# A change to a kernel

A Trainium2 kernel in raw Bass. Each change is traced through the code before it is run; then its result is given, and at the end why.

## The inputs

From the reference program:

~~~python
D_MODEL = 1024
BATCH = 1
SEQ = 512
DEPTH = 1
DEC_BATCH = 1
DEC_SEQ = 2048
PAST_LEN = 128
N_MEM = 256
BRANCH_W = 512
N_BRANCH = 3
EPS = 1e-6
GLA_HEADS = 4
GLA_DK = 64
GLA_DV = 128
GLA_RANK = 16
GLA_TAU = 16.0
GLA_CHUNK = 64
GLA_Q = GLA_HEADS * GLA_DK
GLA_V = GLA_HEADS * GLA_DV
DIFF_HEADS = 4
DIFF_HD = 64
DIFF_DV = 2 * DIFF_HD
DIFF_QK = DIFF_HEADS * 2 * DIFF_HD
DIFF_V = DIFF_HEADS * DIFF_DV
Q_BLOCK = 128
CROSS_HEADS = 4
CROSS_HD = 128
CROSS_Q = CROSS_HEADS * CROSS_HD
SPLITS = (GLA_Q, GLA_Q, GLA_V, 2 * GLA_RANK, BRANCH_W,
          DIFF_QK, DIFF_QK, DIFF_V, BRANCH_W,
          CROSS_Q, BRANCH_W, N_BRANCH * D_MODEL)
IN_COLS = GLA_Q * 2 + GLA_V + 2 * GLA_RANK + BRANCH_W + DIFF_QK * 2 + DIFF_V + BRANCH_W + CROSS_Q + BRANCH_W + N_BRANCH * D_MODEL
kernel_name = "hybrid_gla_diffattn_memxattn_encoder"
_drawn_inputs = setup_inputs
def setup_inputs(seed: int = 0) -> dict:
    key = jax.random.key(seed)
    ks = jax.random.split(key, 17)
    f32 = jnp.float32
    nrm = lambda k, s: jax.random.normal(k, s, f32)
    return {
        "x_prompt": nrm(ks[0], (BATCH, SEQ, D_MODEL)),
        "x_sample": nrm(ks[1], (DEC_BATCH, DEC_SEQ, D_MODEL)),
        "mem_prompt": nrm(ks[2], (BATCH, N_MEM, D_MODEL)),
        "mem_sample": nrm(ks[3], (DEC_BATCH, N_MEM, D_MODEL)),
        "norm_g": 1.0 + 0.02 * nrm(ks[4], (DEPTH, D_MODEL)),
        "w_in": nrm(ks[5], (DEPTH, D_MODEL, IN_COLS)) * D_MODEL ** -0.5,
        "gla_gate_w2": nrm(ks[6], (DEPTH, 2, GLA_RANK, GLA_Q)) * GLA_RANK ** -0.5,
        "gla_gate_b": 0.1 * nrm(ks[7], (DEPTH, 2, GLA_Q)),
        "gla_norm_g": 1.0 + 0.02 * nrm(ks[8], (DEPTH, GLA_DV)),
        "diff_lambda": 0.1 * nrm(ks[9], (DEPTH, 4, DIFF_HD)),
        "diff_norm_g": 1.0 + 0.02 * nrm(ks[10], (DEPTH, DIFF_DV)),
        "mem_norm_g": 1.0 + 0.02 * nrm(ks[11], (DEPTH, D_MODEL)),
        "w_mem_kv": nrm(ks[12], (DEPTH, D_MODEL, 2 * CROSS_Q)) * D_MODEL ** -0.5,
        "w_branch": nrm(ks[13], (DEPTH, N_BRANCH, BRANCH_W, D_MODEL)) * BRANCH_W ** -0.5,
        "w_out": nrm(ks[14], (DEPTH, D_MODEL, D_MODEL)) * D_MODEL ** -0.5,
        "final_norm_g": 1.0 + 0.02 * nrm(ks[15], (D_MODEL,)),
    }
def setup_inputs(seed=0):
    import zlib
    import numpy as np
    out = dict(_drawn_inputs(seed))
    spreads = {}
    factors = {'norm_g': 3.57,
     'gla_gate_b': 4.502,
     'gla_norm_g': 8.0,
     'diff_lambda': 8.0,
     'diff_norm_g': 8.0,
     'mem_norm_g': 8.0,
     'final_norm_g': 2.859}
    for name, (base, spread) in spreads.items():
        noise = np.random.default_rng([zlib.crc32(name.encode()), seed]).standard_normal(out[name].shape)
        drawn = base * np.exp(spread * noise) if base else spread * noise
        out[name] = __import__('jax').numpy.asarray(drawn.astype(out[name].dtype))
    for name, factor in factors.items():
        out[name] = (out[name] * factor).astype(out[name].dtype)
    return out
~~~

## The kernel

This version passes the check below. Parts that the changes do not touch are left out, as marked.

~~~python
import concourse.bass as bass
from concourse import mybir
from contextlib import ExitStack
from dataclasses import dataclass
import numpy as np
FP32 = mybir.dt.float32
FP32R = mybir.dt.float32r
I32 = mybir.dt.int32
ALU = mybir.AluOpType
ACT = mybir.ActivationFunctionType
AXX = mybir.AxisListType.X
P = 128
D = 1024
KT = D // P
SEQS = (512, 2048)
TOK = sum(SEQS)
N_MEM = 256
# ... lines 18 to 24 left out
GV = 128
# ... lines 26 to 41 left out
BACKWARD_CHUNKS = [LAST_CHUNK - 1, LAST_CHUNK - 2, LAST_CHUNK, *range(LAST_CHUNK - 2)]
FORWARD_UNITS = [(c, n) for c in FORWARD_CHUNKS for n in [*range(H), *range(Z_BLOCKS, N_ZG)]]
BACKWARD_UNITS = [(c, n) for c in BACKWARD_CHUNKS for n in range(H, Z_BLOCKS)]
class Mem:
    def __init__(self, nc, ctx, phase):
        self.nc, self.ctx, self.phase = nc, ctx, phase
# ... lines 48 to 53 stand in the diff
        s = self.nc.alloc_semaphore(f"{self.phase}_{name}")
        self.allocated.append(s)
        return s
    def block(self, used, last=False, shared=None):
        def clear():
            used.extend(self.allocated)
# ... lines 60 to 63 left out
        if shared is not None:
# ... lines 65 to 78 left out
class Early:
# ... lines 80 to 90 left out
    def load_w(self, sp, which, w_zg, units):
        for u, (_, n) in enumerate(units[:self.RAW]):
# ... lines 93 to 96 left out
    def split_decay(self, dve, raw, pick):
# ... lines 98 to 101 left out
        step(dve.tensor_tensor(raw, raw, whole, ALU.subtract))
# ... lines 103 to 107 left out
class Ahead:
    HD, KC, TMAX = 64, 512, max(SEQS)
    KS = TMAX // KC
    def __init__(self, nc, ctx, featT, featT_lo, alibi_dram):
        m = Mem(nc, ctx, "ahead")
        self.table = m.sb("table", [P, 2 * self.TMAX - P], side="right")
        self.k = m.sb("k", [P, self.KS, 2, self.KC], FP32R, side="right")
        self.q_high = m.sb("q_high", [P, 2, 2, CH], FP32R, side="right")
        self.q_low = m.sb("q_low", [P, 2, 2, CH], FP32R, side="right")
# ... lines 117 to 119 left out
        self.featT, self.featT_lo, self.alibi = featT, featT_lo, alibi_dram[:, ALIBI_MID - (self.TMAX - P):ALIBI_MID + self.TMAX]
        self.near = slice(self.TMAX - SEQS[0], self.TMAX - P + SEQS[0])
    def zero(self, pool):
        pool.memset(self.q_low[self.HD:, :, :, :].bitcast(FP32), 0.0).then_inc(self.zeroed, 1)
    def load_k(self, sp, s, h, cols):
        HD = self.HD
# ... lines 126 to 128 left out
    def load_q(self, sp, b, h, tok):
        HD = self.HD
# ... lines 131 to 151 left out
    for _ in range(3):
# ... lines 153 to 158 left out
    for _ in range(3):
# ... lines 160 to 162 left out
def product3(pe, out, a_hi, a_lo, b_hi, b_lo, first, last):
    pe.matmul(out, a_hi, b_hi, start=first, stop=False)
    pe.matmul(out, a_hi, b_lo, start=False, stop=False)
    return pe.matmul(out, a_lo, b_hi, start=False, stop=last)
def phase_project(nc, used, h, early, w_zg, w2, w2_pick, ident, x_all, gains, ident_dram, w_stream, w_narrow, w_values, w_mem, w_mem_values, hT_hi, hT_lo, featT, featT_lo, narrowT, values,
                  memkT, mem_v):
    with ExitStack() as ctx:
        m = Mem(nc, ctx, "proj")
        HD = 64
        BANKS, TT, COLS, SLOTS, OUTS, NC = 4, CH // P, W // P, 2, 3, TOK // CH
        STREAM, MEMC, RAW, NR = N_FEAT, TOK // CH, Early.RAW, 2 * RANK
        units = []
# ... lines 175 to 180 left out
        first_unit = [min(u for u, x in enumerate(units) if x[1] == c) for c in range(NC + 1)] + [len(units)]
# ... lines 182 to 186 left out
        stream_units = [u for u, x in enumerate(units) if x[0] == "stream"]
        stream_pieces = [n for n, x in enumerate(pieces) if x[0] == "stream"]
        piece_of = {u: n for u, n in zip(stream_units, stream_pieces)}
        order_of = {n: i for i, n in enumerate(stream_pieces)}
        split_at = {}
        for n, x in enumerate(pieces):
# ... lines 193 to 232 left out
        def in_parts(u):
            kind, c, i, _ = units[u]
            return kind == "stream" and c < MEMC and DQ_BLOCK <= i < CQ_BLOCK
        part_units = [u for u in range(len(units)) if in_parts(u)]
        narrow_units = [u for u, x in enumerate(units) if x[0] == "narrow"]
# ... lines 238 to 297 left out
        def _(act):
# ... lines 299 to 326 left out
            def evacuate(u):
                kind, c, i, t = units[u]
                act.wait_ge(unit_done, u + 1)
                if u >= OUTS:
# ... lines 331 to 333 left out
                    if in_parts(u - OUTS):
                        act.wait_ge(low_out, part_units.index(u - OUTS) + 1)
                if in_parts(u):
                    scale = HD ** -0.5 / SLOPES[i - DQ_BLOCK] if i < DK_BLOCK else 1.0
                    act.activation(out[:, u % OUTS].bitcast(FP32R), acc[:, u % BANKS], ACT.Copy, scale=scale).then_inc(evacuated, 1)
                elif kind == "narrow":
                    act.activation(out[0:NR, u % OUTS], acc[NR:2 * NR, u % BANKS], ACT.Copy).then_inc(gate_steps, 1)
                    act.wait_ge(gate_steps, 3 * c + 2)
                    act.activation(out[0:NR, u % OUTS].bitcast(FP32R), acc[0:NR, u % BANKS], ACT.Copy).then_inc(evacuated, 1)
                else:
                    act.activation(out[:, u % OUTS], acc[:, u % BANKS], ACT.Copy).then_inc(evacuated, 1)
# ... lines 345 to 360 left out
            def high_resident(n):
                act.wait_ge(raw_in[n % RAW], 16 * (n // RAW + 1))
                act.activation(split_into(n)[0], raw_of(n), ACT.Copy).then_inc(hi_resident, 1)
# ... lines 364 to 392 left out
            for b in range(2):
                act.wait_ge(low_stored[b], 16 * (len(part_units) // 2))
            act.wait_ge(gate_stored, 32 * NC)
        @block.vector
        def _(dve):
# ... lines 398 to 427 left out
            def low_part(u):
# ... lines 429 to 433 left out
                dve.scalar_tensor_tensor(out_lo[:, n % 2], acc[:, u % BANKS], scale, out[:, u % OUTS], ALU.mult, ALU.subtract).then_inc(low_out, 1)
            def gate_parts(u):
# ... lines 436 to 440 left out
                dve.tensor_tensor(out[NR:2 * NR, s], near, out[0:NR, s], ALU.subtract).then_inc(gate_steps, 1)
# ... lines 442 to 465 left out
        def _(pool):
            for n in range(len(pieces)):
# ... lines 468 to 472 left out
                pool.tensor_tensor(lo, raw_of(n), hi, ALU.subtract).then_inc(lo_split, 1)
        @block.tensor
        def _(pe):
# ... lines 476 to 498 left out
            def product(u):
                kind, c, i, t = units[u]
                b = c % 2
                if u >= BANKS:
                    pe.wait_ge(evacuated, u - BANKS + 1)
                    if in_parts(u - BANKS):
                        pe.wait_ge(low_out, part_units.index(u - BANKS) + 1)
# ... lines 506 to 549 left out
N_TYPES = len(LEVELS) + 2
# ... lines 551 to 571 left out
class Dense:
# ... lines 573 to 576 left out
        self.units, self.count, self.buffers, self.targets, self.silu = units, len(units), H_BUFFERS, targets, silu
# ... lines 578 to 601 left out
    def load_h(self, sp, index, pieces):
        hT_hi, hT_lo, _, _ = self.dram
        c, b = self.chunks[index], index % self.buffers
        cols = slice(c * CH, (c + 1) * CH)
        if index >= self.buffers and 0 in pieces:
            sp.wait_ge(self.unit_done, self.first_of[index - self.buffers + 1])
# ... lines 608 to 619 left out
        c, n, _ = self.place(u)
# ... lines 621 to 623 left out
        for index in range(self.held, self.buffers):
# ... lines 625 to 629 left out
        for index in range(self.buffers, len(self.chunks)):
# ... lines 631 to 636 left out
    def high(self, act, u):
# ... lines 638 to 643 left out
        act.activation(self.w_hi[:, s], self.raw[:, u % self.RAW], ACT.Copy).then_inc(self.hi_split, 1)
    def evacuate(self, act, u):
# ... lines 646 to 650 left out
        else:
            act.activation(self.out[:, u % self.OUTS], self.acc[:, u % self.banks], ACT.Copy).then_inc(self.evacuated, 1)
# ... lines 653 to 662 left out
    def low(self, pool, u):
        s = u % self.WEIGHTS
        pool.wait_ge(self.hi_split, u + 1)
        pool.tensor_tensor(self.w_lo[:, s], self.raw[:, u % self.RAW], self.w_hi[:, s], ALU.subtract).then_inc(self.lo_split, 1)
    def products(self, pe, slot):
        self.products_until(pe, self.targets[slot])
    def products_until(self, pe, count):
        high = 2 * KT
        while self.emitted < count:
# ... lines 672 to 676 left out
            c, n, index = self.place(u)
# ... lines 678 to 699 left out
def phase_gla_forward(nc, used, h, early, ident, featT, narrowT, w2, v_dram, sums_dram, picked_dram, diag_dram,
                      o_dram, qb_dram, kb_dram, decb_dram, hT_hi, hT_lo, w_zg, zg, project_stores):
    with ExitStack() as ctx:
        m = Mem(nc, ctx, "glaf")
        S, PAIRS, NL = 2, H // 2, len(LEVELS)
# ... lines 705 to 741 left out
        t_ps = otd_ps[:, 0, PAIRS * GV:].rearrange("p (a s) -> p a s", a=PAIRS)
# ... lines 743 to 745 left out
        qk_in, v_in = (m.sems(n, S) for n in ("qk_in", "v_in"))
# ... lines 747 to 782 left out
        def _(sp):
            def load_tile(j):
# ... lines 785 to 788 left out
                sp.dma_start(v[:, b].rearrange("p h v -> p (h v)"), v_dram[tok, :]).then_inc(v_in[b], 16)
# ... lines 790 to 811 left out
        def _(pe):
# ... lines 813 to 842 left out
            for j in range(N):
# ... lines 844 to 876 left out
                pe.wait_ge(v_in[b], 16 * (j // S + 1))
# ... lines 878 to 894 left out
        def _(act):
# ... lines 896 to 921 left out
            def take_keys(j, d):
# ... lines 923 to 928 left out
                act.activation(k_tok[:, d].rearrange("p a s -> p (a s)"), t_ps.rearrange("p a s -> p (a s)"), ACT.Copy).then_inc(k_ready, 1)
# ... lines 930 to 933 left out
            act.activation(sums[:, :, :], sums_raw, ACT.Copy).then_inc(sums_ready, 1)
            dense.copies(act, FIRST_PRODUCTS)
            for j in range(N):
# ... lines 937 to 948 left out
                act.activation(dec[:, :], X[:, 1, :, INTER, 0], ACT.Copy).then_inc(dec_ready, 1)
# ... lines 950 to 967 left out
                act.activation(o[:, b].rearrange("p (a z v) -> p z a v", z=2, v=GV),
                               o_ps.rearrange("p z (a v) -> p z a v", v=GV), ACT.Copy).then_inc(o_ready, 1)
# ... lines 970 to 974 left out
        def _(dve):
            def decays(j):
# ... lines 977 to 983 left out
                dve.tensor_tensor(L_lo[:, b], L[:, :, :, :], L_hi[:, b], ALU.subtract).then_inc(L_steps, 1)
# ... lines 985 to 998 left out
            def mix(j, d, a):
                b, shape = j % S, [P, N_TYPES - 1, P]
# ... lines 1001 to 1006 left out
                dve.tensor_tensor(Q[:, d, a], X[:, d, a, 1:N_TYPES],
                                  qk[:, b, a].unsqueeze(1).broadcast_to(shape), ALU.mult).then_inc(mixed, 1)
            for j in range(N):
# ... lines 1010 to 1038 left out
                for d in range(2):
                    for n in range(NL):
# ... lines 1041 to 1043 left out
                        shape = [P, H, P // 2 // half, half]
# ... lines 1045 to 1066 left out
def phase_gla_backward(nc, used, shared, h, early, ahead, ident, v_dram, o_dram, qb_dram, kb_dram, decb_dram, gain_dram, item_hi, item_lo, hT_hi, hT_lo, w_zg, zg, o_stored, back_stored, zg_stores, dead):
    with ExitStack() as ctx:
        m = Mem(nc, ctx, "glab")
        S, L, PAIRS = 2, 3, H // 2
# ... lines 1071 to 1091 left out
        t_ps = m.ps("t_ps", [P, S, H, P])
# ... lines 1093 to 1111 left out
        for semaphore, _ in late:
# ... lines 1113 to 1115 left out
        def group_of(n):
            return sum(n >= first for first in FIRSTS) - 1
# ... lines 1118 to 1175 left out
        def _(pe):
            def turn(n):
# ... lines 1178 to 1180 left out
                for h in range(H):
                    done = pe.transpose(t_ps[:, n % S, h], normed_o[:, n % S, h], ident[:, :])
# ... lines 1183 to 1205 left out
        def _(dve):
# ... lines 1207 to 1210 left out
            def item(n):
# ... lines 1212 to 1216 left out
                dve.tensor_tensor(prod[:, b], t_ps[:, b], z[:, b], ALU.mult).then_inc(gated, 1)
                dve.wait_ge(out_high, n + 1)
                dve.tensor_tensor(out_lo[:, b], prod[:, b], out_hi[:, b], ALU.subtract).then_inc(out_ready, 1)
            for n in range(N):
# ... lines 1221 to 1247 left out
                var, tmp = (t_ps[:, n % S, 0, i * H:(i + 1) * H] for i in range(2))
# ... lines 1249 to 1260 left out
        def _(act):
# ... lines 1262 to 1269 left out
            def take(n):
# ... lines 1271 to 1274 left out
                act.activation(out_hi[:, b].rearrange("p h t -> p (h t)"), prod[:, b].rearrange("p h t -> p (h t)"), ACT.Copy).then_inc(out_high, 1)
# ... lines 1276 to 1290 left out
class DiffEnd:
# ... lines 1292 to 1294 left out
    dve_turn: object
# ... lines 1296 to 1301 left out
    values_done: object
    units: int
    aT_ready: object
    turned: object
    y_ready: object
    outT_ready: object
    stores: list
def phase_diff(nc, used, shared, ahead, front, ident, v_dram, lambda_dram, gain_dram, zg, item_hi, item_lo, gla):
    with ExitStack() as ctx:
        m = Mem(nc, ctx, "diff")
# ... lines 1312 to 1317 stand in the diff
        NG = len(groups)
        TURNS = NG * G
        units = [heads[n][1] // KC for n, _ in groups]
        chunks_before = [G * sum(units[:i]) for i in range(NG + 1)]
        KS = TMAX // KC
# ... lines 1323 to 1330 stand in the diff
        sq = m.sb("sq", [P, G * P])
        y = m.sb("y", [P, G * P])
        z = m.sb("z", [P, 2, G * P])
        out_hi, out_lo = (m.sb(f"out_{s}", [P, 2, G * P], FP32R) for s in ("hi", "lo"))
        ones = m.sb("ones", [P, P])
        gain = m.sb("gain", [P, 1])
        lam_products = m.sb("lam_products", [P, 2, HD])
        lam = m.sb("lam", [P, 6])
        mx = m.sb("mx", [P, SLOTS, 2, TMAX // KC])
        neg_max = m.sb("neg_max", [P, SLOTS, 2])
        sums = m.sb("sums", [P, 4, G, 2])
# ... lines 1342 to 1347 stand in the diff
        n_ps = m.ps("n_ps", [P, G * P])
        lam_sem, gain_in = (m.sem(n) for n in ("lam_sem", "gain_in"))
        k_in, q_in, table_in = ahead.k_in, ahead.q_in, ahead.table_in
        m.allocated += ahead.semaphores
        v_in = m.sems("v_in", 2)
# ... lines 1353 to 1357 left out
        max_ready = m.sem("max_ready")
        p_ready = m.sem("p_ready")
        ratio_steps = m.sem("ratio_steps")
        near_done = m.sem("near_done")
        far_scaled = m.sem("far_scaled")
# ... lines 1363 to 1368 stand in the diff
        squares_summed = m.sem("squares_summed")
        norm_steps = m.sem("norm_steps")
        spread = m.sem("spread")
        z_in = m.sems("z_in", 2)
        y_ready = m.sem("y_ready")
# ... lines 1374 to 1380 left out
        class Turn:
            def __init__(self, t):
                self.n, self.live = t, t < TURNS
                self.g = t // G
                self.slot, self.j = t % SLOTS, t % G
                if self.live:
                    self.head, self.t0 = groups[self.g]
                    self.first, self.T, self.h = heads[self.head]
                    self.tile = (self.t0 - self.first) // P + self.j
                    self.units = self.T // KC
                    self.c0 = chunks_before[self.g] + self.j * self.units
                    self.opens_group = self.j == 0
                    self.opens_head = self.opens_group and self.g == first_group[self.head]
        class Old:
            def __init__(self, t):
                self.g, self.quarter = (t - LAG) // G, (t - LAG) % G
                self.head = groups[self.g][0]
                self.nk = heads[self.head][1] // P
                self.units = units[self.g]
                self.k0 = chunks_before[self.g] + self.quarter * self.units
        def old_of(t):
            return Old(t) if LAG <= t < TURNS + LAG else None
        def closing(t):
            g = (t - LAG) // G - 1
# ... lines 1405 to 1410 stand in the diff
            for half, dram in ((out_hi, item_hi), (out_lo, item_lo)):
                sp.dma_start(dram[H + heads[head][2], :, t0:t0 + CH], half[:, g % 2].bitcast(FP32)).then_inc(stored[g % 2], 16)
        @block.sync
        def _(sp):
            def load_k(n):
                head, c = keys[n]
                first, T, h = heads[head]
                s, cols = n % KS, slice(first + c * KC, first + (c + 1) * KC)
                if n >= KS:
                    old, oc = keys[n - KS]
                    sp.wait_ge(scores_done, chunks_before[first_group[old + 1]] - heads[old][1] // KC + oc + 1)
                ahead.load_k(sp, s, h, cols)
            def load_q(g):
                head, t0 = groups[g]
                b, h = g % 2, heads[head][2]
# ... lines 1426 to 1428 left out
            def load_v(head):
                first, T, h = heads[head]
                b = head % 2
                if head >= 2:
                    sp.wait_ge(values_done, chunks_before[first_group[head - 1]])
                sp.dma_start(v[:, b, 0:T // P], v_dram[first:first + T, h * P:(h + 1) * P].rearrange("(n p) v -> p n v", p=P)).then_inc(v_in[b], 16)
            def load_z(g):
                head, t0 = groups[g]
                if g >= 2:
                    sp.wait_ge(gated, g - 1)
                sp.dma_start(z[:, g % 2], zg[H + heads[head][2], :, t0:t0 + CH]).then_inc(z_in[g % 2], 16)
# ... lines 1440 to 1454 left out
            for g in range(NG):
                head = groups[g][0]
# ... lines 1457 to 1461 left out
                for n in range(1, len(heads)):
                    if g == first_group[n - 1] + (n > 1):
                        load_v(n)
                if g + 1 == first_group[head + 1]:
                    for n in range(KS, len(keys)):
                        if keys[n][0] == head + 1:
# ... lines 1468 to 1472 left out
            combined(TURNS - 2)
            front.load_memory(sp, 0)
            combined(TURNS - 1)
# ... lines 1476 to 1478 left out
            combined(TURNS)
# ... lines 1480 to 1482 left out
        def pool_turn(pool, t):
            def far(o):
                half = slice(o.T // 2, o.T)
# ... lines 1486 to 1494 left out
            def low_output(g):
                pool.wait_ge(out_high, g + 1)
                pool.tensor_tensor(out_lo[:, g % 2], y[:, :], out_hi[:, g % 2], ALU.subtract).then_inc(out_ready, 1)
            if 1 <= t <= TURNS:
                far(Turn(t - 1))
            if closing(t - 2) is not None:
# ... lines 1501 to 1508 left out
        def pe_turn(pe, t):
            def scores(n, c):
                chunk = n.c0 + c
                key, b = keys.index((n.head, c)), n.g % 2
# ... lines 1513 to 1525 left out
            def transposes(o, c):
                unit = o.k0 + c
                kt = o.quarter * o.units + c
                if o.quarter == 0 and c == 0:
                    pe.wait_ge(near_done, G * (o.g + 1))
                if 2 * kt >= o.nk - 1:
# ... lines 1532 to 1537 stand in the diff
            def values(o, c):
                unit = o.k0 + c
                kt = o.quarter * o.units + c
                if kt == 0:
                    if o.g == first_group[o.head]:
# ... lines 1543 to 1548 stand in the diff
                    pe.wait_ge(ones_ready, 1)
                pe.wait_ge(sq_ready, g + 1)
                pe.wait_ge(y_ready, g)
                for j in range(G):
                    done = pe.matmul(n_ps[:, j:j + 1], sq[:, j * P:(j + 1) * P], ones[:, 0:1], start=True, stop=True)
                done.then_inc(squares_summed, 1)
            def spread_scale(g):
                pe.wait_ge(norm_steps, (g + 1) * NORM_STEPS)
                for j in range(G):
                    done = pe.transpose(n_ps[:, j * P:(j + 1) * P], stat[:, 2, j:j + 1].broadcast_to([P, P]), ident[:, :])
                done.then_inc(spread, 1)
            n, o, g = Turn(t), old_of(t), closing(t)
            ku = o.units if o else 0
            nu = n.units if n.live else 0
            opens = ku and o.quarter == 0
            if opens:
                for c in range(min(2, nu)):
                    scores(n, c)
            for c in range(2):
                if c < ku:
                    transposes(o, c)
                if c < nu and not opens:
                    scores(n, c)
            if closing(t - 1) is not None:
                spread_scale(closing(t - 1))
            if g is not None:
                sum_squares(g)
            for c in range(max(ku, nu - 2)):
# ... lines 1577 to 1580 left out
                if c + 2 < nu:
# ... lines 1582 to 1585 left out
            pe.wait_ge(ahead.zeroed, 1)
            for t in range(OWN):
                pe_turn(pe, t)
        def evacuate(act, t, c):
            unit = old_of(t).k0 + c
# ... lines 1591 to 1597 stand in the diff
                if o.g >= 4:
                    act.wait_ge(norm_steps, (o.g - 3) * NORM_STEPS)
                act.activation(p[:, o.slot, i, 0:o.T], p[:, o.slot, i, 0:o.T], ACT.Exp, bias=neg_max[:, o.slot, i:i + 1],
                               accum_out=sums[:, o.g % 4, o.j, i:i + 1]).then_inc(p_ready, 1)
            def take_output(g):
                act.wait_ge(values_done, chunks_before[g + 1])
                act.wait_ge(y_ready, g)
                act.activation(outT[:, :], oT_ps[:, :], ACT.Copy).then_inc(outT_ready, 1)
# ... lines 1606 to 1608 left out
            def high_output(g):
# ... lines 1610 to 1612 left out
                act.activation(out_hi[:, g % 2], y[:, :], ACT.Copy).then_inc(out_high, 1)
            o, e, g = old_of(t), Turn(t - 1) if 1 <= t <= TURNS else None, closing(t)
            if g is not None:
# ... lines 1616 to 1621 left out
            if ku > 1:
                evacuate(act, t, 1)
            if e:
                exponentials(e, 1)
            for c in range(2, ku):
# ... lines 1627 to 1632 stand in the diff
            act.wait_ge(lam_steps, 2)
            act.activation(lam[:, 2:4], lam[:, 0:2], ACT.Exp).then_inc(lam_exp, 1)
            for t in range(OWN):
                act_turn(act, t)
        def dve_turn(dve, t):
            def mixing_weight():
# ... lines 1639 to 1643 left out
                step(dve.tensor_tensor(lam[:, 4:5], lam[:, 3:4], lam[:, 2:3], ALU.subtract))
                step(dve.tensor_scalar(lam[:, 5:6], lam[:, 4:5], 1.0, -LAMBDA_INIT, ALU.mult, ALU.add))
            def bias_max(n, c):
                if n.n == 0 and c == 0:
                    dve.wait_ge(table_in, 16)
                if n.opens_head and n.j == 0 and c == 0 and n.T == TMAX:
# ... lines 1650 to 1654 left out
                start = TMAX - P - n.tile * P + c * KC
                for i in range(2):
                    dve.tensor_tensor_reduce(out=p[:, n.slot, i, c * KC:(c + 1) * KC], in0=s_ps[:, (n.c0 + c) % 2, i],
                                             in1=table[:, start:start + KC], scale=SLOPES[n.h], scalar=-3.0e38, op0=ALU.add, op1=ALU.max,
# ... lines 1659 to 1664 left out
            def combine(o):
                near = slice(0, o.T // 2)
# ... lines 1667 to 1680 left out
            def normalise(g):
# ... lines 1682 to 1686 left out
                var, tmp = (n_ps[:, i * G:(i + 1) * G] for i in range(1, 3))
                step(dve.scalar_tensor_tensor(var, n_ps[:, 0:G], 1.0 / P, stat[:, 0], ALU.mult, ALU.add))
                rsqrt_by_psum(step, dve, stat[:, 2], var, tmp)
            def scale_output(g):
# ... lines 1691 to 1693 left out
                    dve.tensor_scalar(gain[:, :], gain[:, :], 1.0 - LAMBDA_INIT, None, ALU.mult).then_inc(gain_ready, 1)
                    dve.wait_ge(gain_ready, 1)
                if g:
                    dve.wait_ge(out_ready, g)
                dve.scalar_tensor_tensor(y[:, :], outT[:, :], gain[:, 0:1], n_ps[:, :], ALU.mult, ALU.mult).then_inc(y_ready, 1)
# ... lines 1699 to 1708 stand in the diff
                    scale_output(closing(t - 1))
            if nu < 2 and closing(t) is not None:
# ... lines 1711 to 1722 stand in the diff
            for t in range(OWN):
                dve_turn(dve, t)
        return DiffEnd(OWN, pe_turn, act_turn, dve_turn, pool_turn, evacuate, store, NG, 2 * chunks_before[NG], biased, values_done, chunks_before[NG], aT_ready, turned,
                       y_ready, outT_ready, [(stored[b], NG // 2 * 32) for b in range(2)])
class Front:
    def __init__(self, nc, ctx, featT, kT_dram, v_dram, zg):
# ... lines 1729 to 1733 left out
        self.kT_in, self.v_in, self.q_in, self.z_in = (m.sems(n, 2) for n in ("kT_in", "v_in", "q_in", "z_in"))
# ... lines 1735 to 1740 left out
    def load_memory(self, sp, g):
        rows_of = slice(g * N_MEM, (g + 1) * N_MEM)
        sp.dma_start(self.kT[:, g], self.kT_dram[:, :, rows_of].rearrange("h p s -> p h s")).then_inc(self.kT_in[g], 16)
        sp.dma_start(self.v[:, g], self.v_dram[rows_of, :].rearrange("(n p) v -> p n v", p=P)).then_inc(self.v_in[g], 16)
@dataclass
class CrossEnd:
# ... lines 1747 to 1752 left out
    values_done: object
# ... lines 1754 to 1757 left out
def phase_cross(nc, used, shared, front, ident, items, item_hi, item_lo, diff):
    with ExitStack() as ctx:
        m = Mem(nc, ctx, "cross")
        HD, MT, SLOTS, LAG = P, N_MEM // P, 4, 3
        SCALE = HD ** -0.5
        N, TT, NC = TOK // P, CH // P, TOK // CH
        BEHIND = LAG + TT + 1
        kT, v, q, z = front.kT, front.v, front.q, front.z
        kT_in, v_in, q_in, z_in = front.kT_in, front.v_in, front.q_in, front.z_in
# ... lines 1767 to 1773 left out
        t_ps = m.ps("t_ps", [P, MT, H * P])
# ... lines 1775 to 1782 left out
        values_done = m.sem("values_done")
# ... lines 1784 to 1788 left out
        CLOSE = diff.first
# ... lines 1790 to 1797 left out
        def _(sp):
# ... lines 1799 to 1805 left out
            diff.store(sp, diff.groups - 2)
            load_q(2)
            diff.store(sp, diff.groups - 1)
            for semaphore, value in diff.stores:
# ... lines 1810 to 1822 left out
        def _(pe):
            def scores(n):
# ... lines 1825 to 1829 left out
                if n == 0:
                    pe.wait_ge(diff.biased, diff.units_biased)
# ... lines 1832 to 1836 left out
            def transposes(n):
                pe.wait_ge(p_scaled, n + 1)
                if n == 0:
                    pe.wait_ge(diff.aT_ready, diff.units)
                for k in range(MT):
                    if n:
                        pe.wait_ge((pT_dve, pT_act)[k], n)
                    for h in range(H):
                        done = pe.transpose(t_ps[:, k, h * P:(h + 1) * P], p[:, n % SLOTS, h, k * P:(k + 1) * P], ident[:, :])
                    done.then_inc(turned, 1)
            def values(unit):
                c, h = divmod(unit, H)
                pe.wait_ge(pT_dve, TT * (c + 1))
                pe.wait_ge(pT_act, TT * (c + 1))
                pe.wait_ge(v_in[sequence(c * TT)], 16)
                if unit == 0:
                    pe.wait_ge(diff.y_ready, diff.groups)
                    pe.wait_ge(diff.outT_ready, diff.groups)
                if unit >= 2:
                    pe.wait_ge(gated, unit - 1)
                for k in range(MT):
                    done = pe.matmul(o_ps[:, unit % 2], v[:, sequence(c * TT), k, h * HD:(h + 1) * HD], pT[:, c % 2, k, h], start=k == 0, stop=k == MT - 1)
                done.then_inc(values_done, 1)
            for n in range(N + BEHIND):
                if n < N:
                    scores(n)
                if n < LAG + 1:
                    if n == LAG:
                        transposes(0)
                    diff.pe_turn(pe, CLOSE + n)
# ... lines 1867 to 1869 left out
                if 0 <= n - LAG < N:
                    transposes(n - LAG)
        @block.scalar
        def _(act):
# ... lines 1874 to 1876 left out
            def exponentials(n):
                act.wait_ge(max_steps, 2 * n + 2)
                if n == 1:
                    act.wait_ge(diff.values_done, diff.units)
# ... lines 1881 to 1887 left out
            def evacuate(n):
                c, t = divmod(n, TT)
                act.wait_ge(turned, 2 * n + 2)
                if n == 0:
                    act.wait_ge(diff.turned, diff.units)
                if c >= 2 and t == 0:
                    act.wait_ge(values_done, H * (c - 1))
                act.activation(pT[:, c % 2, 1, :, t * P:(t + 1) * P], t_ps[:, 1].rearrange("p (h t) -> p h t", h=H), ACT.Copy).then_inc(pT_act, 1)
            def high_output(unit):
                c, h = divmod(unit, H)
                if c >= 2:
                    act.wait_ge(stored[c % 2], 32 * H * (c // 2))
                act.wait_ge(gated, unit + 1)
                act.activation(out_hi[:, c % 2, h], prod[:, unit % 2], ACT.Copy).then_inc(out_high, 1)
            diff.act_turn(act, CLOSE)
            act.wait_ge(max_steps, 2)
            for h in range(H):
                diff.evacuate(act, CLOSE + 1, h)
                done = exponential(0, h)
            done.then_inc(p_ready, 1)
            diff.act_turn(act, CLOSE + 2)
            for n in range(1, N + BEHIND):
                if n < N:
                    exponentials(n)
                if n == LAG + 1:
                    diff.act_turn(act, CLOSE + 3)
                if 0 <= n - LAG < N:
                    evacuate(n - LAG)
# ... lines 1916 to 1920 left out
        def _(dve):
# ... lines 1922 to 1933 left out
            def evacuate(n):
                c, t = divmod(n, TT)
                dve.wait_ge(turned, 2 * n + 1)
                if n == 0:
                    dve.wait_ge(diff.turned, diff.units)
                if c >= 2 and t == 0:
                    dve.wait_ge(values_done, H * (c - 1))
                dve.tensor_copy(pT[:, c % 2, 0, :, t * P:(t + 1) * P], t_ps[:, 0].rearrange("p (h t) -> p h t", h=H)).then_inc(pT_dve, 1)
            def product(unit):
                c, h = divmod(unit, H)
                dve.wait_ge(z_in[c % 2], 16 * (c // 2 + 1))
                dve.wait_ge(values_done, unit + 1)
                if unit >= 2:
                    dve.wait_ge(out_ready, unit - 1)
                dve.tensor_tensor(prod[:, unit % 2], o_ps[:, unit % 2], z[:, c % 2, h], ALU.mult).then_inc(gated, 1)
            def low_output(unit):
                c, h = divmod(unit, H)
                dve.wait_ge(out_high, unit + 1)
                dve.tensor_tensor(out_lo[:, c % 2, h], prod[:, unit % 2], out_hi[:, c % 2, h], ALU.subtract).then_inc(out_ready, 1)
            for n in range(N + BEHIND + 1):
                if n < N:
                    maximum(n)
                if n == LAG - 1:
                    diff.dve_turn(dve, CLOSE + 2)
                if 0 <= n - 1 < N:
                    invert(n - 1)
                if 0 <= n - BEHIND - 1 < N:
                    low_output(n - BEHIND - 1)
                if 0 <= n - BEHIND < N:
                    product(n - BEHIND)
                if 0 <= n - LAG < N:
                    evacuate(n - LAG)
                if n == LAG:
                    diff.dve_turn(dve, CLOSE + 3)
# ... lines 1968 to 1970 left out
        def _(pool):
            diff.pool_turn(pool, CLOSE)
            for n in range(N):
                if n == LAG + 1:
                    diff.pool_turn(pool, CLOSE + 4)
                pool.wait_ge(inverted, n + 1)
                pool.tensor_tensor(p[:, n % SLOTS], p[:, n % SLOTS], inverse[:, n % 2].unsqueeze(2).broadcast_to([P, H, N_MEM]), ALU.mult).then_inc(p_scaled, 1)
        return CrossEnd(store, NC, scores_done, N, turned, 2 * N, values_done, gated, N, p_ready, [(stored[b], 32 * H * ((NC + 1 - b) // 2)) for b in range(2)])
class Items:
    RAW, SLOTS, SPLIT = 4, 4, 3
    def __init__(self, nc, ctx, item_hi, item_lo, w_br):
        m = Mem(nc, ctx, "items")
        self.raw = m.sb("raw", [P, self.RAW, W // P, P], side="right")
        self.w_in = m.sems("w_in", self.RAW)
        self.w_hi, self.w_lo = (m.sb(f"w_{s}", [P, self.SLOTS, W // P, P], FP32R, side="right") for s in ("hi", "lo"))
        self.hi_split, self.lo_split = m.sem("hi_split"), m.sem("lo_split")
        self.w_br = w_br
        self.hi, self.lo = (m.sb(f"br_{s}", [P, 3 * H, CH], FP32R, side="right") for s in ("hi", "lo"))
# ... lines 1989 to 1993 left out
    def high(self, act, u):
        act.wait_ge(self.w_in[u % self.RAW], 16 * (u // self.RAW + 1))
        act.activation(self.w_hi[:, u % self.SLOTS], self.raw[:, u % self.RAW], ACT.Copy).then_inc(self.hi_split, 1)
    def low(self, dve, u):
        s = u % self.SLOTS
        dve.wait_ge(self.hi_split, u + 1)
        dve.tensor_tensor(self.w_lo[:, s], self.raw[:, u % self.RAW], self.w_hi[:, s], ALU.subtract).then_inc(self.lo_split, 1)
# ... lines 2001 to 2004 left out
def phase_merge(nc, used, items, x_all, zg, item_hi, item_lo, w_br, w_o, final_gain, y, shared, cross):
    with ExitStack() as ctx:
# ... lines 2007 to 2051 left out
        def _(sp):
# ... lines 2053 to 2078 left out
            def load_wo(kt):
                if kt >= XS:
                    sp.wait_ge(wo_low, kt - XS + 1)
                sp.dma_start(x[:, kt % XS], w_o[:, kt]).then_inc(wo_in[kt % XS], 16)
# ... lines 2083 to 2092 left out
            for kt in range(XS):
                load_wo(kt)
# ... lines 2095 to 2122 left out
        def _(act):
# ... lines 2124 to 2135 left out
            def high_sum(c, d):
# ... lines 2137 to 2140 left out
                act.activation(me_hi[:, d], total[:, n % 2], ACT.Copy).then_inc(me_high, 1)
# ... lines 2142 to 2146 left out
            def wo_split(kt):
                act.wait_ge(wo_in[kt % XS], 16 * (kt // XS + 1))
                if kt == 0:
                    act.wait_ge(cross.values_done, cross.units)
                act.activation(wo_hi[:, kt], x[:, kt % XS], ACT.Copy).then_inc(wo_high, 1)
# ... lines 2152 to 2170 left out
        def _(pool):
            for kt in range(KT):
                pool.wait_ge(wo_high, kt + 1)
                if kt == 0:
                    for semaphore, value in cross.stores:
                        pool.wait_ge(semaphore, value)
                pool.tensor_tensor(wo_lo[:, kt], x[:, kt % XS], wo_hi[:, kt], ALU.subtract).then_inc(wo_low, 1)
        @block.tensor
        def _(pe):
            def branch(u):
# ... lines 2181 to 2187 left out
                for w in range(WT):
# ... lines 2189 to 2191 left out
                    done = product3(pe, acc[:, s], w_hi[:, u % WS, w], w_lo[:, u % WS, w], br_hi[:, n], br_lo[:, n], w == 0, w == WT - 1)
# ... lines 2193 to 2215 left out
        def _(dve):
            def low_sum(c, d):
                n = c * KT + d
                dve.wait_ge(me_high, n + 1)
                dve.tensor_tensor(me_lo[:, d], total[:, n % 2], me_hi[:, d], ALU.subtract).then_inc(me_ready, 1)
# ... lines 2221 to 2266 left out
def build(nc, x_all, gains, w_stream, w_glr, w_values, w_mem, w_mem_values, w2, w2_pick, gla_sums, gla_picked, gla_diag,
# ... lines 2268 to 2279 left out
    with ExitStack() as ctx:
        Mem(nc, ctx, "left").sb("margin", [P, 96])
# ... lines 2282 to 2285 left out
        with ExitStack() as ahead_ctx:
# ... lines 2287 to 2303 left out
            diff = phase_diff(nc, used, shared, ahead, front, ident_tile, diff_v, lambdas, diff_gain, zg, item_hi, item_lo, gla)
# ... lines 2305 to 2367 left out
~~~

## The check

Each version is built for the chip and then run in the instruction-level simulator with its race detector on. The run must end, and the outputs must be finite and agree with the reference within bounds. A version can fail by a data race, a semaphore race, a deadlock, NaN or inf, wrong values, a read of memory that it has not written, or a refusal by the build. The simulator fills memory that was never written with NaN and refuses most reads of bytes that still belong to an earlier tile. The race detector takes semaphore waits and drains, with what follows from them, as order. Queue order serves between TensorE's matmuls and transposes, except in the row-tile case below; on another engine it does not order a compute instruction's write after an earlier compute instruction's read, whatever the distance. It also counts as data races, when nothing orders them, two engines on one PSUM bank and 32-partition quadrant, reads included; two matmuls from different row tiles of one tiling mode into one bank and quadrant; and two Pool instructions in which different Q7 cores both read or both write the same 16 partitions, the cores being counted from each operand's start partition. A wait on an engine's compute instruction covers its earlier compute instructions. Most reads of SBUF or PSUM bytes last written under another tensor's name are refused, padding included.

## Change 1, to the kernel above

~~~diff
--- before.py
+++ after.py
@@ -48,6 +48,9 @@
         self.allocated = []
     def sb(self, name, shape, dtype=FP32, side="left"):
         return self.ctx.enter_context(self.nc.sbuf_tensor(f"{self.phase}_{name}", shape, dtype, side=side))
+    def beneath(self, name, shape, dtype=FP32, side="left"):
+        with self.nc.sbuf_tensor(f"{self.phase}_{name}", shape, dtype, side=side) as under_the_next_one:
+            return under_the_next_one
     def ps(self, name, shape):
         return self.ctx.enter_context(self.nc.psum_tensor(f"{self.phase}_{name}", shape, FP32))
     def sem(self, name):
@@ -1312,6 +1315,7 @@
         gla_stores = gla.stores
         m.allocated += [semaphore for semaphore, _ in gla_stores]
         HD, G, LAG, TMAX, KC, SLOTS = 64, 4, 5, max(SEQS), 512, 3
+        QUARTERS, PARTED = TMAX // KC, 2
         heads = [(sum(SEQS[:g]), T, h) for g, T in enumerate(SEQS) for h in range(H)]
         groups = [(n, first + c * CH) for n, (first, T, h) in enumerate(heads) for c in range(T // CH)]
         first_group = [min(i for i, (n, _) in enumerate(groups) if n == head) for head in range(len(heads))] + [len(groups)]
@@ -1323,8 +1327,10 @@
         keys = [(n, c) for n, (_, T, _) in enumerate(heads) for c in range(T // KC)]
         k, q_high, q_low, table = ahead.k, ahead.q_high, ahead.q_low, ahead.table
         p = front.p
+        v_lo = m.beneath("v_lo", [P, 2, TMAX // P, P], FP32R)
         v = m.sb("v", [P, 2, TMAX // P, P])
         a = m.sb("a", [P, 2, G, TMAX])
+        aT_lo = m.beneath("aT_lo", [P, 2, G * P], FP32R)
         aT = m.sb("aT", [P, 2, G * P])
         lam_in = m.sb("lam_in", [P, 2, 2, HD])
         outT = m.sb("outT", [P, G * P])
@@ -1342,6 +1348,8 @@
         inverse = m.sb("inverse", [P, SLOTS])
         ratio = m.sb("ratio", [P, SLOTS])
         stat = m.sb("stat", [P, 4, G])
+        v_hi = m.sb("v_hi", [P, 2, QUARTERS, P], FP32R)
+        aT_hi = m.sb("aT_hi", [P, G * P], FP32R)
         s_ps = m.ps("s_ps", [P, 2, 2, KC])
         t_ps = m.ps("t_ps", [P, 2, G * P])
         oT_ps = m.ps("oT_ps", [P, G * P])
@@ -1363,6 +1371,8 @@
         far_done = m.sem("far_done")
         turned = m.sem("turned")
         aT_ready = m.sem("aT_ready")
+        aT_low = m.sem("aT_low")
+        v_high, v_low = m.sem("v_high"), m.sem("v_low")
         values_done = m.sem("values_done")
         outT_ready = m.sem("outT_ready")
         sq_ready = m.sem("sq_ready")
@@ -1405,6 +1415,20 @@
             return g if (t - LAG) % G == 0 and 0 <= g < NG else None
         LAST = TURNS + LAG + 1
         OWN = LAST - 3
+        def in_parts(t, c):
+            o = old_of(t)
+            return c == PARTED and o is not None and o.units == QUARTERS
+        part_units = [old_of(t).k0 + PARTED for t in range(TURNS + LAG) if in_parts(t, PARTED)]
+        def parts_until(unit):
+            return sum(u <= unit for u in part_units)
+        def splits_at(t):
+            for head in range(len(heads)):
+                if units[first_group[head]] == QUARTERS and t == G * first_group[head] + QUARTERS - 1:
+                    return head
+            return None
+        LONG = [head for head, (_, T, _) in enumerate(heads) if T == TMAX]
+        def in_quarters(buffer, head):
+            return buffer[:, head % 2].rearrange("p (q c) v -> p q c v", c=QUARTERS)[:, :, PARTED]
         def store(sp, g):
             head, t0 = groups[g]
             sp.wait_ge(out_ready, g + 1)
@@ -1532,6 +1556,8 @@
                     pe.wait_ge(far_done, G * (o.g + 1))
                 if unit >= 2:
                     pe.wait_ge(aT_ready, unit - 1)
+                if unit - 2 in part_units:
+                    pe.wait_ge(aT_low, parts_until(unit - 2))
                 for j in range(G):
                     done = pe.transpose(t_ps[:, unit % 2, j * P:(j + 1) * P], a[:, o.g % 2, j, kt * P:(kt + 1) * P], ident[:, :])
                 done.then_inc(turned, 1)
@@ -1543,6 +1569,11 @@
                         pe.wait_ge(v_in[o.head % 2], (o.head // 2 + 1) * 16)
                     pe.wait_ge(outT_ready, o.g)
                 pe.wait_ge(aT_ready, unit + 1)
+                if unit in part_units:
+                    pe.wait_ge(v_low, LONG.index(o.head) + 1)
+                    pe.wait_ge(aT_low, parts_until(unit))
+                    product3(pe, oT_ps[:, :], v_hi[:, o.head % 2, o.quarter], v_lo[:, o.head % 2, kt], aT_hi[:, :], aT_lo[:, unit % 2], kt == 0, kt == o.nk - 1).then_inc(values_done, 1)
+                    return
                 pe.matmul(oT_ps[:, :], v[:, o.head % 2, kt], aT[:, unit % 2], start=kt == 0, stop=kt == o.nk - 1).then_inc(values_done, 1)
             def sum_squares(g):
                 if g == 0:
@@ -1591,7 +1622,7 @@
             act.wait_ge(turned, unit + 1)
             if unit >= 2:
                 act.wait_ge(values_done, unit - 1)
-            act.activation(aT[:, unit % 2], t_ps[:, unit % 2], ACT.Copy).then_inc(aT_ready, 1)
+            act.activation(aT_hi[:, :] if unit in part_units else aT[:, unit % 2], t_ps[:, unit % 2], ACT.Copy).then_inc(aT_ready, 1)
         def act_turn(act, t):
             def exponentials(o, i):
                 act.wait_ge(max_ready, o.n + 1)
@@ -1627,6 +1658,10 @@
                 evacuate(act, t, c)
             if closing(t - 1) is not None:
                 high_output(closing(t - 1))
+            if splits_at(t) is not None:
+                head = splits_at(t)
+                act.wait_ge(v_in[head % 2], (head // 2 + 1) * 16)
+                act.activation(v_hi[:, head % 2], in_quarters(v, head), ACT.Copy).then_inc(v_high, 1)
         @block.scalar
         def _(act):
             act.wait_ge(gla.recycled, gla.runs)
@@ -1699,10 +1734,15 @@
                 dve.wait_ge(y_ready, g + 1)
                 dve.wait_ge(z_in[g % 2], 16 * (g // 2 + 1))
                 dve.tensor_tensor(y[:, :], y[:, :], z[:, g % 2], ALU.mult).then_inc(gated, 1)
+            def low_of_turned(unit):
+                dve.wait_ge(aT_ready, unit + 1)
+                dve.tensor_tensor(aT_lo[:, unit % 2], t_ps[:, unit % 2], aT_hi[:, :], ALU.subtract).then_inc(aT_low, 1)
             n, e = Turn(t), Turn(t - 1) if 1 <= t <= TURNS else None
             nu = n.units if n.live else 0
             for c in range(nu):
                 bias_max(n, c)
+                if in_parts(t, c):
+                    low_of_turned(old_of(t).k0 + c)
                 if c == 1 and closing(t) is not None:
                     normalise(closing(t))
                 if c == 1 and closing(t - 1) is not None:
@@ -1711,12 +1751,18 @@
                 normalise(closing(t))
             if nu < 2 and closing(t - 1) is not None:
                 scale_output(closing(t - 1))
+            if nu == 0 and in_parts(t, PARTED):
+                low_of_turned(old_of(t).k0 + PARTED)
             if n.live:
                 maximum(n)
             if t == 0:
                 mixing_weight()
             if e:
                 combine(e)
+            if splits_at(t) is not None:
+                head = splits_at(t)
+                dve.wait_ge(v_high, LONG.index(head) + 1)
+                dve.tensor_tensor(in_quarters(v_lo, head), in_quarters(v, head), v_hi[:, head % 2], ALU.subtract).then_inc(v_low, 1)
         @block.vector
         def _(dve):
             dve.wait_ge(gla.recycled, gla.runs)
~~~

### Trace

1. The diff, hunk by hunk.
- `beneath` makes a tensor, closes its context and returns the handle, so the next `sb` should take its bytes.
- `QUARTERS, PARTED = TMAX // KC, 2` gives 4 and 2.
- `v_lo` lies under `v`, and `aT_lo` under `aT`; `v_lo` and `aT_lo` are FP32R.
- `v_hi` adds 2·4·128·4 = 4096 bytes per partition and `aT_hi` adds 2048.
- Semaphores `aT_low`, `v_high` and `v_low` are new.
- `in_parts`, `part_units`, `parts_until`, `splits_at`, `LONG` and `in_quarters` are helpers.
- PE: `transposes` gets a wait on `aT_low`; `values` gets a `product3` route.
- ACT: `evacuate` picks `aT_hi` for part units; `act_turn` ends with the `v_hi` split.
- DVE: `low_of_turned`, called after `bias_max(n, c)` or when `nu == 0`, and the `v_lo` split at the end of `dve_turn`.
- `phase_cross` has no hunk.

2. Constants. `out_hi` and `out_lo` are `[P, 2, G * P]` and each slot is stored to `t0:t0 + CH`, so CH = 512. Heads 0-3 have T = 512 with 1 group each; heads 4-7 have T = 2048 with 4 groups each. `first_group` = [0,1,2,3,4,8,12,16,20], NG = 20, TURNS = 80. `units` is 1 or 4. `chunks_before[4]` = 16, `[19]` = 256, `[20]` = 272. LAST = 86 and OWN = 83. Part units are 18, 22, ..., 270, which is 64 of them, all even, so slot 0.

3. Do the aliases give a read under the wrong name? The ACT split reads `v` after `v_in`, written under `v` by DMA. The DVE subtract reads `v` and writes the same elements under `v_lo`. For kt = 4q+2, PE reads `v_lo[:, b, kt]`, which is what `in_quarters` selects; the other kt read `v`. For `aT` slot 0, unit 18 is written and read as `aT_lo`, then unit 20 is rewritten as `aT` by ACT. The names agree. Whether the builder takes a handle whose context is closed rests on allocator code not printed.

4. Is `aT_hi`, with one copy, overwritten early? Unit 22 is evacuated after `values_done` ≥ 21, so product 18 is over. That product waited for `aT_low`, so DVE's read is over too. DVE writes `aT_lo` slot 0 for unit 18 after `aT_ready` ≥ 19, and ACT had waited for `values_done` ≥ 17, which ends the read of unit 16. ACT rewrites slot 0 for unit 20 after `values_done` ≥ 19. All ordered.

5. PSUM. DVE reads `t_ps[:, 0]` for unit 18 only after ACT's read completed (`aT_ready` ≥ 19). PE's transpose of unit 20 waits on `if unit - 2 in part_units:` for `aT_low`. The Trainium skill's PSUM page counts two engines on one bank and quadrant as a collision, reads included; the two waits keep all three apart.

6. Accumulation and operands. `product3` gets first = (kt == 0) and last = (kt == 15), both false for kt = 2, 6, 10, 14, so it only adds inside the group opened at kt = 0. Stationary is [128,128] and moving is [128,512], one bank. All four operands are FP32R outputs of ACT or DVE. The dropped lo·lo term is tiny. The values stay right.

7. `v_hi` timing. Head 4: the split is at t = 4·4+3 = 19; `load_v(4)` is issued at g = 4 and waits `values_done` ≥ 12, reached in turn 16. First use is unit 18 in turn 21, needing `v_low` ≥ 1. Head 6: the split at t = 51 follows `v_in`, whose load waited for all of head 4's products, so overwriting `v_hi[:, 0]` is safe. The SP lines 1457 to 1461 are left out.

8. Middle turn, t = 21. PE issues scores 0 and 1 and transposes 0 and 1; the following loop's lines are partly hidden, but `if c + 2 < nu:` puts score 2 ahead of value 2. DVE does `bias_max(n, 2)`, then waits `aT_ready` ≥ 19, fed by ACT's `evacuate` of c = 2, which follows exponentials of turn 20 that need only DVE turn 20. No cycle shows. Turns 80 to 82 have nu = 0 and use the added `if nu == 0 and in_parts(t, PARTED):` line.

9. Last turns. `for t in range(OWN): dve_turn(dve, t)` covers turns 0 to 82. At t = 82, quarter = 77 % 4 = 1, k0 = 256+4 = 260, part unit 262, the 62nd. So `aT_low` is 62 when the diff phase's own vector stream ends. Turn 83: quarter 2, k0 = 264, part unit 266, the 63rd. Turn 84: quarter 3, k0 = 268, part unit 270, the 64th. Who emits `low_of_turned(266)` and `low_of_turned(270)`?

10. In `phase_cross`, CLOSE = 83. PE calls `diff.pe_turn(pe, CLOSE + n)` for n = 0..3, so turns 83 and 84 are issued with their `values`. ACT calls `diff.act_turn(act, CLOSE)` and `diff.evacuate(act, CLOSE + 1, h)`, so `aT_hi` is written for 266, and the evacuation of 270 is issued. The vector loop calls only `diff.dve_turn(dve, CLOSE + 2)` and `diff.dve_turn(dve, CLOSE + 3)`, turns 85 and 86. There `old_of` is None, since t < 85 fails, so no `low_of_turned` is emitted.

11. Could a hidden line call turns 83 and 84 on DVE? Lines 1922 to 1933 are left out, ahead of `evacuate`, where `maximum` and `invert` must be defined. Before the change, `dve_turn` at 83 was empty: not live, e is None (t > 80), `closing(83)` has remainder 2, `closing(82)` remainder 1. At 84, remainders are 3 and 2, empty again. The streams skip empty turns: pool calls only 83 (`closing(81)` = 18) and 87 (`closing(85)` = 19). The calls at 85 and 86 are exactly the turns with `normalise(19)` and `scale_output(19)`. The shown call sites therefore look complete.

12. Consequence. In turn 83, PE reaches c = 2: `pe.wait_ge(aT_low, parts_until(266))` needs 63 and the count stays 62. Transposing unit 268 would need 63 too. PE stops, `values_done` stays at 266, and ACT's evacuation of unit 268 waits for a transpose that never comes. Cross scores stop as PE is stuck, then DVE, pool and the stores stop.

13. Weighing. The buffers, banks and names of the split are ordered in the body of the loop. What remains is the tail handed to the cross phase, where two increments of `aT_low` have no issuer in the printed lines. That halt is independent of schedule. The lesser doubts are the closed-context handle and 6 KiB of space with no total. The forecast is a hang in turn 83, unless the hidden DVE lines issue turns 83 and 84.

Verdict before the run: it deadlocks (chance of passing: 10 in 100).

### Result

The version deadlocked.

~~~text
DeadlockException: Deadlock detected!
simulate(): machine quiescent with 46 timeline(s) still parked — deadlock:
  core 0 I-30435: parked on SemWait { wait: SyncWait { sync_type: semaphore, id: 138, ant_name: Some("cross_scores_done"), wait_mode: sem_ge_imm, wait_value: Some(4), wait_reg: None }, receive_overhead_ns: 0 }
  core 0 I-30553: parked on SemWait { wait: SyncWait { sync_type: semaphore, id: 245, ant_name: Some("diff_aT_low"), wait_mode: sem_ge_imm, wait_value: Some(63), wait_reg: None }, receive_overhead_ns: 29 }
  core 0 I-31060: parked on SemWait { wait: SyncWait { sync_type: semaphore, id: 243, ant_name: Some("diff_turned"), wait_mode: sem_ge_imm, wait_value: Some(269), wait_reg: None }, receive_overhead_ns: 4 }
  core 0 I-31323: parked on SemWait { wait: SyncWait { sync_type: semaphore, id: 138, ant_name: Some("cross_scores_done"), wait_mode: sem_ge_imm, wait_value: Some(2), wait_reg: None }, receive_overhead_ns: 7 }
[cut]
~~~

## Trying a fix

Steps 9 to 12 found it. The wait for diff_aT_low 63 is PE's for unit 266 in turn 83; diff_turned 269 is ACT's for unit 268; cross_scores_done 2 is likely maximum(1). The cross vector loop must also issue DVE turns 83 and 84. The message is cut.

~~~diff
--- before.py
+++ after.py
@@ -2000,6 +2000,6 @@
                 if n < N:
                     maximum(n)
-                if n == LAG - 1:
-                    diff.dve_turn(dve, CLOSE + 2)
+                if n < LAG:
+                    diff.dve_turn(dve, CLOSE + n)
                 if 0 <= n - 1 < N:
                     invert(n - 1)
~~~

Turn 83 now follows maximum(0) and turn 84 follows maximum(1), so aT_low reaches 63 before scores(1) and 64 before scores(2) is needed. Both turns emit only low_of_turned; turn 85 keeps its place. PE's wait for 64 also puts DVE's last t_ps read before transposes(0). ACT's evacuation of unit 270 needs only maximum(0). Hidden cross allocations over aT_hi or aT_lo, and tolerance, remain lesser risks. Chance of passing: 85 in 100.

The patched version passed the check.

The run confirms that the two vector turns supply the missing increments, and the check finds no second fault; the patched version was not run on a chip. It cures the fault and keeps the whole change. In `phase_cross` the DVE now takes each of the last two low parts before the next `maximum`. The forecast's "needs only maximum(0)" is false: unit 270's evacuation also waits for `turned` ≥ 271 and `values_done` ≥ 269. "Hidden cross allocations" was a guess at left-out lines.

## Why change 1 failed

The rule is in the code: `aT_low` rises by 1 with each `low_of_turned`, so a `wait_ge` on it needs as many of those calls as its value. Before the change the two vector turns were empty, so leaving them out of `phase_cross` was harmless. A chip would hang too, since the Trainium skill's page on debugging hangs names an unsatisfiable semaphore wait as a cause; not run.

The trace in hindsight. Steps 9, 10 and 12 decided it and hold. Step 11 rested on the left-out lines before `evacuate` in the vector stream; its inference from the empty turns was sound, and the result bears out that no hidden line issues turns 83 and 84. Step 3's doubt about the closed-context handle and step 13's about space are settled for the build, since the version reached the simulator, and the patched version passed with both as they were. Steps 7 and 8 leaned partly on left-out SP and PE lines; the run got past those turns.

To carry over. When a change adds work to a per-turn helper whose last turns are issued by a later phase, list for each engine which turns that phase calls and count the new semaphore's increments to its highest wait. A turn skipped because it used to be empty may no longer be.
